# A change to a kernel

A Trainium2 kernel in Tile. Each change is traced through the code before it is run; then its result is given, and at the end why.

## The inputs

From the reference program:

~~~python
D_MODEL = 2048
BATCH = 1
SEQ = 512
DEPTH = 1
CHUNK = 64
D_MIX = D_MODEL
D_CONV = D_MIX // 2
CONV_GROUPS = 16
D_RWKV = D_MIX - D_CONV
RWKV_HEAD = 64
N_RWKV_HEADS = D_RWKV // RWKV_HEAD
CONV_WIDTH = 31
D_DECAY_LORA = 64
D_AAA_LORA = 64
D_GATE_LORA = 160
N_GROUPS = 4
EXPERTS_PER_GROUP = 8
N_EXPERTS = N_GROUPS * EXPERTS_PER_GROUP
TOP_K = 2
D_EXPERT = 512
MOE_BLOCK = 128
RMS_EPS = 1e-6
LN_EPS = 1e-5
GN_EPS = 64e-5
D_IN = 2 * D_CONV + 3 * D_RWKV + D_DECAY_LORA + D_AAA_LORA + D_GATE_LORA
D_SHIFT = D_IN - 2 * D_CONV
HEAD_DIM = 64
N_Q_HEADS = D_MODEL // 128
N_KV_HEADS = 4
Q_PER_KV = N_Q_HEADS // N_KV_HEADS
ATTN_W = N_Q_HEADS * HEAD_DIM
KV_W = N_KV_HEADS * HEAD_DIM
WINDOW = 128
BLOCK = 128
SSM_W = D_MODEL // 2
GROUP = 16
N_GROUPS_2 = SSM_W // GROUP
STATE = 64
IN_SIZES = (ATTN_W, KV_W, KV_W, ATTN_W, SSM_W, SSM_W, D_MODEL, D_MODEL)
IN_W = sum(IN_SIZES)
NORM_EPS = 1e-6
_drawn_inputs = setup_inputs
def setup_inputs(seed=0):
    out = dict(first_inputs(seed))
    for name, value in second_inputs(seed + 1).items():
        if name != "x":
            out[name + "_2"] = value
    return out
def setup_inputs(seed=0):
    import zlib
    import numpy as np
    out = dict(_drawn_inputs(seed))
    spreads = {}
    factors = {'conv_ln_b': 3.121,
     'w_lora_up': 4.907,
     'k_k': 3.623,
     'gn_g': 3.386,
     'gn_b': 3.27,
     'router_group_b': 6.141,
     'router_expert_b': 5.189,
     'norm_final': 2.785,
     'norm_w_2': 8.0,
     'q_norm_w_2': 8.0,
     'k_norm_w_2': 8.0,
     'sinks_2': 30.418,
     'A_re_2': 64.0,
     'A_im_2': 64.0,
     'log_dt_2': 64.0,
     'B_re_2': 64.0,
     'B_im_2': 64.0,
     'C_re_2': 64.0,
     'C_im_2': 64.0,
     'b_glu_2': 53.397}
    for name, (base, spread) in spreads.items():
        noise = np.random.default_rng([zlib.crc32(name.encode()), seed]).standard_normal(out[name].shape)
        drawn = base * np.exp(spread * noise) if base else spread * noise
        out[name] = __import__('jax').numpy.asarray(drawn.astype(out[name].dtype))
    for name, factor in factors.items():
        out[name] = (out[name] * factor).astype(out[name].dtype)
    return out
~~~

## The kernel

This version passes the check below. Parts that the changes do not touch are left out, as marked.

~~~python
import math
from contextlib import ExitStack
import numpy as np
import concourse.bass as bass
import concourse.tile as tile
from concourse import mybir
F32 = mybir.dt.float32
F32R = mybir.dt.float32r
BF16 = mybir.dt.bfloat16
I32 = mybir.dt.int32
# ... lines 11 to 17 stand in the diff
T = 512
D = 2048
KT = 16
LC = 4
NCH = T // LC
CONV = ((), (), (0,), (), (2,), (), (4,), ())
FILL = (1, 3, 5, 6, 7)
POOL = (0, 1, 2, 4, 3)
# ... lines 26 to 34 left out
VEC2 = {"q_norm": 0, "k_norm": 1, "b_glu": 2, "D": 18, "g1": 26, "g2": 42, "gg": 58}
# ... lines 36 to 39 left out
def split(nc, x, h, l, eng=None):
    nc.scalar.activation(h, x, AF.Copy)
# ... lines 42 to 47 left out
    def tile(self, *args, **kw):
        self.n += 1
        return self.pools[(self.n - 1) // 2 % len(self.pools)].tile(*args, **kw)
def setup(k):
    nc, tc, ctx = k.nc, k.tc, k.ctx
    c = k.const = ctx.enter_context(tc.tile_pool(name="const", bufs=1))
    k.ident = c.tile([128, 128], F32, name="ident")
    nc.vector.memset(k.ident, 1.0)
    nc.gpsimd.affine_select(k.ident, k.ident, pattern=[[1, 128]], compare_op=OP.is_equal, fill=0.0, base=0,
                            channel_multiplier=-1)
# ... lines 58 to 77 left out
def weights(k, src, kts, m, key="w", eng=None):
    nc = k.nc
    raw = k.wraw.tile([128, kts, m], F32, name=key + "raw")
    k.wload = nc.sync.dma_start(raw, src)
# ... lines 82 to 85 left out
def mm3(nc, ps, ah, al, bh, bl, first, last):
    nc.tensor.matmul(ps, ah, bh, start=first, stop=False)
    nc.tensor.matmul(ps, ah, bl, start=False, stop=False)
    nc.tensor.matmul(ps, al, bh, start=False, stop=last)
def dense(k, src, act, kts, m, chunk=4, key="w", eng=None, fill=None):
# ... lines 91 to 93 left out
    for k0 in range(0, kts, chunk):
        n = min(chunk, kts - k0)
        wh, wl = weights(k, src[:, k0:k0 + n], n, m, key, eng)
# ... lines 97 to 109 left out
def rsqrt(k, pool, x, shape, out=None):
# ... lines 111 to 114 left out
    nc.scalar.activation(t, y, AF.Square)
# ... lines 116 to 120 left out
def token_rstd(k, pool, ssq, n, eps, name):
    nc = k.nc
    m = ssq.shape[1]
    r = pool.tile([128, m], F32, name=name)
    nc.vector.tensor_scalar(r, ssq, 1.0 / n, eps, op0=OP.mult, op1=OP.add)
    nc.gpsimd.tensor_tensor(r, r, k.mhalf[:, 0:m], op=OP.pow)
    return r
def phase_a(k):
# ... lines 129 to 138 left out
    for h in range(2):
        s = slice(h * 64, (h + 1) * 64)
        for i, op in enumerate((OP.is_gt, OP.is_ge)):
            nc.gpsimd.affine_select(upper[s, i], upper[s, i], pattern=[[1, 64]], compare_op=op, fill=0.0, base=0,
                                    channel_multiplier=-1)
# ... lines 144 to 159 left out
    k.psd = keep.enter_context(tc.tile_pool(name="psd", bufs=4, space=PSUM))
    psr = keep.enter_context(tc.tile_pool(name="psr", bufs=4, space=PSUM))
    tmp = keep.enter_context(tc.tile_pool(name="tmp", bufs=2, side=LEFT))
    uctx = ExitStack()
    up = uctx.enter_context(tc.tile_pool(name="u", bufs=1, side=LEFT))
    uh = up.tile([128, KT, T], F32R, name="uh")
    ul = up.tile([128, KT, T], F32R, name="ul")
    pl = [k.psd.tile([128, T], F32, name="pd") for _ in range(2)]
    with ExitStack() as s:
        xp = s.enter_context(tc.tile_pool(name="xin", bufs=4, side=RIGHT))
        acc = xp.tile([128, T], F32, name="acc", bufs=1)
        for i in range(KT):
            xt = xp.tile([128, T], F32, name="xt")
            nc.sync.dma_start(xt, a["xT"][:, i])
            g = vec(k, "norm_mix", i)
            nc.scalar.activation(uh[:, i], xt, AF.Copy, scale=g)
# ... lines 176 to 178 left out
            for ps, (wh, wl) in zip(pl, ws):
                mm3(nc, ps, wh[:, i % 4], wl[:, i % 4], uh[:, i], ul[:, i], i == 0, i == KT - 1)
            if i:
                sq = xp.tile([128, T], F32, name="xsq")
                nc.scalar.activation(sq, xt, AF.Square)
                nc.gpsimd.tensor_add(acc, acc, sq)
            else:
                nc.scalar.activation(acc, xt, AF.Square)
        pr = psr.tile([128, T], F32, name="pr")
        nc.tensor.matmul(pr, k.ones, acc, start=True, stop=True)
        nc.vector.tensor_scalar(acc, pr, 1.0 / D, 1e-6, op0=OP.mult, op1=OP.add)
        rsqrt(k, xp, acc, [128, T], R)
    un = (uh, ul)
    def shifted(ps, mi, x):
        sc = tmp.tile([128, T], F32, name="sg")
        nc.vector.tensor_mul(sc, ps, R)
        nc.scalar.activation(x, sc, AF.Copy, scale=omu[:, mi:mi + 1])
        o = VEC["mu_r"][0] + mi
        nc.vector.scalar_tensor_tensor(x[:, 1:], sc[:, 0:T - 1], k.vec[:, o:o + 1], x[:, 1:], op0=OP.mult,
                                       op1=OP.add)
        return x
    dH = tc.dram_tile([4, 128, 3 * 512], F32, name="dH")
    def w_out(half, held=None):
        mh, ml = mix[half]
        for i, n in enumerate((3, 0, 1, 2) if half else range(4)):
            ns = slice(n * 512, (n + 1) * 512)
# ... lines 205 to 211 stand in the diff
                    ts = slice(t * 128, (t + 1) * 128)
                    mm3(nc, ps[t], mh[:, j, ts], ml[:, j, ts], wh[:, 0], wl[:, 0], j == 0 and ps is not held,
# ... lines 214 to 230 stand in the diff
        sgm = tmp.tile([128, T], F32, name="sg")
        nc.vector.tensor_mul(sgm, pg, R)
        nc.scalar.activation(sgm, sgm, AF.Sigmoid)
        nc.gpsimd.tensor_mul(sgm, sgm, R)
        pv = dense(k, a["w_conv"][p, 0], un, KT, 128)
        ug = cp.tile([128, T + 30], F32, name="ug", bufs=bufs)
        nc.gpsimd.memset(ug[:, 0:30], 0.0)
        nc.vector.tensor_mul(ug[:, 30:], pv, sgm)
        return ug
    def conv_taps(p, ug):
# ... lines 241 to 248 left out
        for j in range(1, 31):
            w = k.vec[:, o + j:o + j + 1]
            if pool:
                pr = cp1.tile([128, T], F32, name="tap")
                nc.scalar.activation(pr, ug[:, j:j + T], AF.Copy, scale=w)
                nc.gpsimd.tensor_add(cv[p], cv[p], pr)
            else:
                nc.vector.scalar_tensor_tensor(cv[p], ug[:, j:j + T], w, cv[p], op0=OP.mult, op1=OP.add)
    def inverse(g):
        with tc.tile_pool(name="inv", bufs=1, side=RIGHT) as ip_:
# ... lines 259 to 268 left out
            def diagonal(src):
                w = LW[0:64]
                nc.scalar.activation(w, src.rearrange("m a b -> m b a"), AF.Copy)
                dT = tc.dram_tile([64, 32, 32], F32, name="dT")
                nc.scalar.dma_start(dT, w)
                for i in range(4):
                    q = slice(i * 16, (i + 1) * 16)
                    nc.scalar.dma_start(dg4[i * 32:(i + 1) * 32, :, i], dT[q].rearrange("g b a -> b g a"))
            def times(x):
                ps = psr.tile([128, 16, 32], F32, name="pr")
# ... lines 279 to 284 left out
            for s in range(31):
                n, m = s + 1, 31 - s
                t = it[:, 0:n * m].rearrange("p (a b) -> p a b", a=n)
                nc.vector.tensor_mul(t, X[:, 0:n, s:s + 1].to_broadcast([128, n, m]),
                                     L[:, s:s + 1, s + 1:].to_broadcast([128, n, m]))
# ... lines 290 to 297 left out
            nc.scalar.activation(ry, ps, AF.Copy)
            ps = times(ry)
            nc.scalar.activation(rx, ps, AF.Copy)
# ... lines 301 to 304 left out
    co = cctx.enter_context(tc.tile_pool(name="convo1", bufs=1, side=RIGHT))
    cp = cp1 = cctx.enter_context(tc.tile_pool(name="conv1", bufs=2, side=RIGHT))
    cv = {}
    rctx = ExitStack()
    rp = rctx.enter_context(tc.tile_pool(name="rw", bufs=2, side=RIGHT))
    r1 = rctx.enter_context(tc.tile_pool(name="r1", bufs=1, side=RIGHT))
    r2 = rctx.enter_context(tc.tile_pool(name="r2", bufs=2, side=RIGHT))
# ... lines 312 to 317 left out
    shifted(pl[0], 24, lo)
    nc.scalar.activation(lo[0:64], lo[0:64], AF.Tanh)
    sq = tmp.tile([128, T], F32, name="sq")
    shifted(pl[1], 25, sq)
    nc.scalar.activation(gd0, sq, AF.Sigmoid)
    sq = tmp.tile([128, T], F32, name="sq")
    shifted(dense(k, a["w_l2"], un, KT, 128), 26, sq)
    nc.scalar.activation(gd1, sq[0:32], AF.Sigmoid)
    dG = tc.dram_tile([8, 128, T], F32, name="dG")
    dY = tc.dram_tile([128, 8, T], F32, name="dYr")
    for p in range(8):
        cs = slice(p * 128, (p + 1) * 128)
# ... lines 330 to 336 left out
        pw = psr.tile([128, T], F32, name="pr")
        nc.tensor.matmul(pw, wa[:, 0], lo, start=True, stop=True)
        sg = r1.tile([128, T], F32, name="sg")
        nc.scalar.activation(sg, pw, AF.Sigmoid, bias=vec(k, "w0", p))
        pa = psr.tile([128, T], F32, name="pr")
# ... lines 342 to 344 left out
        nc.vector.tensor_tensor_scan(sg, resets.rearrange("p c t -> p (c t)"), sg, 0.0, op0=OP.mult, op1=OP.add)
        pt = r1.tile([128, 8, 65], F32, name="pt")
        nc.vector.memset(pt[:, :, 0:1], 1.0)
        nc.scalar.activation(pt[:, :, 1:65], c3(sg), AF.Exp, scale=-EXPC)
        ip = r1.tile([128, T], F32, name="ip")
        nc.scalar.activation(ip, sg, AF.Exp, scale=EXPC)
        nc.scalar.activation(pc[:, p], pt[:, :, 64], AF.Copy)
        kkr = r1.tile([128, T], F32, name="kkr")
        nc.scalar.activation(kkr, kx, AF.Copy, scale=vec(k, "k_k", p))
        sq = r1.tile([128, T], F32, name="sq")
        nc.scalar.activation(sq, kkr, AF.Square)
        pn = psr.tile([128, T], F32, name="pr")
        head_sums(k, pn, sq, r1, "hs")
        nc.vector.tensor_scalar(sq, pn, 1e-24, None, op0=OP.max)
# ... lines 359 to 368 left out
        pb = psr.tile([128, T], F32, name="pr")
# ... lines 370 to 375 left out
        pg = psr.tile([128, T], F32, name="pr")
# ... lines 377 to 379 left out
        nc.scalar.activation(gt, pg, AF.Copy, scale=vec(k, "gn_g", p))
# ... lines 381 to 387 left out
                ps = psr.tile([128, 4, 2, 64], F32, name="pr")
# ... lines 389 to 403 left out
            ps = psr.tile([128, 4, 128], F32, name="pr")
# ... lines 405 to 407 left out
            ps = psr.tile([128, 4, 128], F32, name="pr")
# ... lines 409 to 437 left out
    bp = sctx.enter_context(tc.tile_pool(name="bd", bufs=2, side=RIGHT))
    yp_ = sctx.enter_context(tc.tile_pool(name="yr", bufs=2, side=RIGHT))
# ... lines 440 to 442 left out
    def chunk(cc, g):
        bd = bp.tile([128, 4, 2, 5, 64], F32, name="bd", bufs=4)
        g4 = slice(4 * g, 4 * g + 4)
        lo_, hi = slice(0, 64), slice(64, 128)
# ... lines 447 to 450 left out
    def finish(y, t):
        ts = slice(t * 128, (t + 1) * 128)
        for q in range(2):
            g4 = slice(4 * q, 4 * q + 4)
            yp = y[:, g4]
            pm = psr.tile([128, 4, 128], F32, name="pr")
            nc.tensor.matmul(pm, k.blk, yp, start=True, stop=True)
            nc.vector.scalar_tensor_tensor(yp, pm, -1.0 / 64, yp, op0=OP.mult, op1=OP.add)
            sq = yp_.tile([128, 4, 128], F32, name="fsq", bufs=1)
            nc.scalar.activation(sq, yp, AF.Square)
            pv = psr.tile([128, 4, 128], F32, name="pr")
            nc.tensor.matmul(pv, k.blk, sq, start=True, stop=True)
            nc.vector.tensor_scalar(sq, pv, 1.0 / 64, 64e-5, op0=OP.mult, op1=OP.add)
            rs = rsqrt(k, tmp, sq, [128, 4, 128])
            nc.vector.tensor_mul(yp, yp, rs)
            gt = yp_.tile([128, 4, 128], F32, name="fgt", bufs=1)
            nc.scalar.dma_start(gt, dG[g4, :, ts].rearrange("a q t -> q a t"))
            bon = yp_.tile([128, 4, 128], F32, name="fbon", bufs=1)
            nc.scalar.dma_start(bon, dB[g4, :, ts].rearrange("a q t -> q a t"))
            nc.gpsimd.tensor_mul(yp, yp, gt)
            nc.gpsimd.tensor_add(yp, yp, bon)
            nc.sync.dma_start(dY[:, g4, ts], yp)
    cur = [chunk(0, g) for g in range(2)]
    for cc in range(8):
        if cc % 2 == 0:
            y = yp_.tile([128, 8, 128], F32, name="y")
        for g in range(2):
            g4 = slice(4 * g, 4 * g + 4)
            bd = cur[g]
            nxt = chunk(cc + 1, g) if cc < 7 else None
            kq = slice(0 if cc else 64, 128)
            pq = psr.tile([128, 2, 4, 64], F32, name="pr")
# ... lines 483 to 488 left out
            nc.scalar.activation(qs, pq[:, 0], AF.Copy)
            state = bd[0:64, :, :, 3]
            if nxt and cc:
                nc.vector.tensor_mul(nxt[0:64, :, :, 3], state,
                                     pc2[:, g4, :, cc:cc + 1].to_broadcast([64, 4, 2, 64]))
            if cc:
# ... lines 495 to 498 left out
                nc.scalar.activation(ys, pq[:, 1], AF.Copy)
            for h in range(2):
                hr = slice(h * 64, (h + 1) * 64)
                pu = psr.tile([64, 4, 64], F32, name="pr")
                for i in range(4):
                    nc.tensor.matmul(pu[:, i], XB[hr, (4 * g + i) * 8 + cc], qs[hr, i], start=True, stop=True)
                nc.scalar.activation(state[:, :, h], pu, AF.Copy)
            if nxt:
                ptt = psr.tile([64, 4, 2, 64], F32, name="pr")
# ... lines 508 to 514 left out
            py = psr.tile([128, 4, 64], F32, name="pr")
# ... lines 516 to 521 left out
            else:
                nc.scalar.activation(ys, py, AF.Copy)
# ... lines 524 to 526 left out
    for i, p in enumerate(FILL):
# ... lines 528 to 537 left out
    with tc.tile_pool(name="ln", bufs=1, side=LEFT) as lp:
# ... lines 539 to 542 left out
        nc.scalar.activation(mean, pm, AF.Copy, scale=1.0 / 1024)
        pv = k.psd.tile([128, T], F32, name="pd")
        for p in range(8):
            nc.vector.tensor_sub(cv[p], cv[p], mean)
            sq = lp.tile([128, T], F32, name="lsq", bufs=2)
            nc.scalar.activation(sq, cv[p], AF.Square)
            nc.tensor.matmul(pv, k.ones, sq, start=p == 0, stop=p == 7)
# ... lines 550 to 556 left out
    sctx.close()
    cpx.close()
    held = w_out(0)
    xctx.close()
    cctx.close()
    k.hctx = ExitStack()
    k.hp = k.hctx.enter_context(tc.tile_pool(name="hp", bufs=1, side=RIGHT))
    k.hT = k.hp.tile([128, KT, T], F32, name="hT")
# ... lines 565 to 575 stand in the diff
        nc.scalar.dma_start(yp, dY[:, p])
        split(nc, yp, mix[1][0][:, p], mix[1][1][:, p])
    w_out(1, held)
    mctx.close()
    keep.close()
def routing_setup(k):
# ... lines 582 to 588 stand in the diff
    k.ssq = c.tile([128, 4, 4], F32, name="ssq")
# ... lines 590 to 601 stand in the diff
                  + [("down", j) for j in range(4)] for e in (p, p + 1)])
    ready = []
    k.loads = 0
    def slot(left=False):
        i = k.loads % sum(NW)
        k.loads += 1
        return W[int(left or i >= NW[0])].tile([128, 4 * 512], F32, name="w")
    def ahead(n=1, most=sum(NW)):
        for _ in range(min(n, most - len(ready))):
            n = next(order)
            ready.append(load(slot(n[1] == "down" and n[0] >= 30), *n))
    def take(*x):
        if not ready:
# ... lines 615 to 637 stand in the diff
    c = k.bc
    hT, lg = k.hT, k.lg
    dX = k.dX = tc.dram_tile([KT, 128, T], F32, name="dX1")
    iota = c.tile([128, 64], F32, name="iota")
    nc.gpsimd.iota(iota, pattern=[[1, 64]], base=1, channel_multiplier=0, allow_small_or_imprecise_dtypes=True)
    ramp = c.tile([128, 8], F32, name="ramp")
    nc.gpsimd.iota(ramp, pattern=[[-1, 8]], base=8, channel_multiplier=0, allow_small_or_imprecise_dtypes=True)
    one16 = c.tile([128, 128], BF16, name="one16")
    nc.gpsimd.memset(one16, 1.0)
    tri16 = c.tile([128, 128], BF16, name="tri16")
    nc.gpsimd.affine_select(tri16, one16, pattern=[[1, 128]], compare_op=OP.is_gt, fill=0.0, base=0,
# ... lines 649 to 661 stand in the diff
    ps0 = ctx.enter_context(tc.tile_pool(name="b_ps0", bufs=1, space=PSUM))
    ps1 = ctx.enter_context(tc.tile_pool(name="b_ps1", bufs=2, space=PSUM))
    ps2 = ctx.enter_context(tc.tile_pool(name="b_ps2", bufs=4, space=PSUM))
    def slots(rank, cols):
        n = rank.shape[2]
        oh = bf.tile([128, 4, n, 64], F32, name="oh")
        nc.vector.tensor_tensor(oh, iota[:, None, None, :].to_broadcast([128, 4, n, 64]),
                                rank[:, :, :, None].to_broadcast([128, 4, n, 64]), op=OP.is_equal)
        pi = ps2.tile([128, cols.shape[2]], F32, name="pb")
        for t in range(4):
            nc.tensor.matmul(pi[0:64 * n], oh[:, t].rearrange("q a s -> q (a s)"), cols[:, t], start=t == 0, stop=t == 3)
# ... lines 673 to 682 stand in the diff
            q = slice(i * 64, (i + 1) * 64)
            nc.vector.tensor_copy(info[q], pi[q, 3 * i:3 * i + 2])
        return info
# ... lines 686 to 702 stand in the diff
        oht = bp.tile([128, 4, 128], F32R, name="oht")
        nc.scalar.activation(oht[0:m], po[0:m], AF.Copy)
        return xT, info, oht
    with ExitStack() as s:
        rt = s.enter_context(tc.tile_pool(name="rt", bufs=1, side=LEFT))
        def tile_(sh, name):
            return rt.tile([128] + sh, F32, name=name)
        ssq = tile_([4], "ssqt")
        nc.vector.reduce_sum(ssq, k.ssq, axis=AX.X)
        r = token_rstd(k, rt, ssq, D, 1e-6, "rstd1")
        nc.vector.tensor_mul(lg, lg, r[:, :, None].to_broadcast([128, 4, 36]))
        nc.vector.tensor_add(lg, lg, k.rb[:, None, :].to_broadcast([128, 4, 36]))
        def first_max(x, n, rampn, nm):
            m = tile_([4], nm + "m")
            nc.vector.reduce_max(m, x, axis=AX.X)
            e = tile_([4, n], nm + "e")
            nc.vector.tensor_tensor(e, x, m[:, :, None].to_broadcast([128, 4, n]), op=OP.is_equal)
            nc.vector.tensor_mul(e, e, rampn[:, None, :].to_broadcast([128, 4, n]))
            m_ = tile_([4], nm + "n")
            nc.vector.reduce_max(m_, e, axis=AX.X)
            nc.vector.tensor_tensor(e, e, m_[:, :, None].to_broadcast([128, 4, n]), op=OP.is_equal)
            return m, e
        gl = lg[:, :, 0:4]
        el = lg[:, :, 4:36].rearrange("q t (g e) -> q t g e", g=4)
        gm, sel = first_max(gl, 4, ramp[:, 0:4], "g")
        pr = tile_([4, 4, 8], "pr")
        nc.vector.tensor_mul(pr, el, sel[:, :, :, None].to_broadcast([128, 4, 4, 8]))
        eg = tile_([4, 8], "eg")
        nc.vector.reduce_sum(eg, pr.rearrange("q t g e -> q t e g"), axis=AX.X)
# ... lines 732 to 737 left out
        nc.vector.tensor_add(both, oh1, oh2)
        sb = sel[:, :, :, None].to_broadcast([128, 4, 4, 8])
        nc.vector.tensor_mul(M, sb, both[:, :, None, :].to_broadcast([128, 4, 4, 8]))
        m3 = M.rearrange("q t g e -> q t (g e)")
        pk = ps2.tile([128, 4, 32], F32, name="pb")
        for t in range(4):
            for i in range(t):
# ... lines 745 to 754 stand in the diff
            nc.scalar.activation(ex, ex, AF.Exp)
            pg = tile_([4], "pg")
            nc.vector.reduce_sum(pg, ex, axis=AX.X)
            nc.vector.reciprocal(pg, pg)
            g1, g2, x2 = tile_([4], "g1"), tile_([4], "g2"), tile_([4], "x2")
            nc.vector.tensor_sub(x2, m2, m1)
            nc.scalar.activation(x2, x2, AF.Exp)
# ... lines 762 to 765 left out
            nc.vector.tensor_mul(oh1, oh1, g1[:, :, None].to_broadcast([128, 4, 8]))
            nc.vector.tensor_mul(oh2, oh2, g2[:, :, None].to_broadcast([128, 4, 8]))
            nc.vector.tensor_add(oh1, oh1, oh2)
            nc.vector.tensor_mul(G2[:, :, :, 0].rearrange("q t (g e) -> q t g e", g=4), sb,
                                 oh1[:, :, None, :].to_broadcast([128, 4, 4, 8]))
            nc.vector.tensor_copy(G2[:, :, :, 1], r[:, :, None].to_broadcast([128, 4, 32]))
            pk = ps2.tile([128, 32], F32, name="pb")
            for t in range(4):
                nc.tensor.matmul(pk, one16, m3[:, t], start=t == 0, stop=t == 3)
            nc.vector.tensor_copy(cnt, pk)
# ... lines 776 to 789 stand in the diff
        for j0 in range(0, KT, 4):
            for wi, which in enumerate(("gate", "up")):
                ws = [load(e, which, j0 // 4) for e in es]
                for j in range(4):
                    for i, w in enumerate(ws):
                        q = slice(i * 64, (i + 1) * 64)
                        nc.tensor.matmul(pgu[wi][q], xT[:, j0 + j, q], w[:, j * 512:(j + 1) * 512],
                                         start=j0 + j == 0, stop=j0 + j == KT - 1)
        if then is not None:
            then()
# ... lines 800 to 808 stand in the diff
        hidT = bp.tile([128, 4, 128], F32, name="hidT", bufs=1)
        nc.scalar.activation(hidT[:, :, nq], ph[:, :, nq], AF.Copy)
        post = last() if last is not None else None
        for n in range(4):
            py = ps1.tile([128, 512], F32, name="py")
            ws = [load(e, "down", n) for e in es]
            for j in range(4):
                for i, w in enumerate(ws):
                    q = slice(i * 64, (i + 1) * 64)
                    nc.tensor.matmul(py[q], hidT[:, j, q], w[:, j * 512:(j + 1) * 512], start=j == 0, stop=j == 3)
            yh = bp.tile([128, 512], F32R, name="yh")
            yl = bp.tile([128, 512], F32R, name="yl")
            nc.scalar.activation(yh[nq], py[nq], AF.Copy, scale=info[nq, 0:1])
            nc.vector.scalar_tensor_tensor(yl[nq], py[nq], info[nq, 0:1], yh[nq], op0=OP.mult, op1=OP.subtract)
            for f in range(4 * n, 4 * n + 4):
                ps = ps2.tile([128, T], F32, name="pb")
                fs = slice((f % 4) * 128, (f % 4) * 128 + 128)
                og = oht[nq].rearrange("q t s -> q (t s)")
                nc.tensor.matmul(ps, yh[nq, fs], og, start=True, stop=False)
                nc.tensor.matmul(ps, yl[nq, fs], og, start=False, stop=True)
                nc.vector.tensor_add(hT[:, f], hT[:, f], ps)
                if post is not None:
                    post(f)
    def prep(p):
        fr[p] = turned(*ready.pop(p))
    def overflow():
# ... lines 835 to 838 left out
        with tc.If(most > 64):
            rank = c.tile([128, 4, 32], F32, name="rank")
            nc.vector.tensor_copy(rank, rankM)
            with tc.For_i(0, T // 64 - 1):
# ... lines 843 to 846 left out
                with tc.For_i(0, 32) as e:
                    left = nc.values_load(ci[0:1, bass.ds(e, 1)], min_val=0, max_val=T)
                    with tc.If(left > 0):
                        re = bp.tile([128, 4, 1], F32, name="re")
                        nc.vector.tensor_copy(re, rank[:, :, bass.ds(e, 1)])
                        ge = bp.tile([128, 4, 1, 3], F32, name="ge")
                        nc.vector.tensor_copy(ge, G2[:, :, bass.ds(e, 1)])
                        main(*turned(*first(re, ge)), (e,), load1)
    def last():
        k.bctx.close()
        k.uctx = ExitStack()
        up = k.uctx.enter_context(tc.tile_pool(name="u2", bufs=1, side=RIGHT))
        u = k.u = up.tile([128, KT, T], F32R, name="u2h"), up.tile([128, KT, T], F32R, name="u2l")
        def post(f):
            g = col(k, "g2", f)
            nc.scalar.activation(u[0][:, f], hT[:, f], AF.Copy, scale=g)
            nc.vector.scalar_tensor_tensor(u[1][:, f], hT[:, f], g, u[0][:, f], op0=OP.mult, op1=OP.subtract)
        return post
    k.ahead(NW[1])
# ... lines 866 to 872 stand in the diff
             last if p == 15 and upto != "b" else None)
        if p == BREAK:
            k.ahead(sum(NW), sum(NW) - 1)
            overflow()
    ctx.close()
    if upto == "b":
        k.bctx.close()
def ssm_weights(k, psr):
    nc, tc, a = k.nc, k.tc, k.a
    k.dWin = tc.dram_tile([2, 128, 32, 128], F32, name="dWin")
    k.dCst = tc.dram_tile([2, 128, 32, 128], F32, name="dCst")
    k.dK = tc.dram_tile([32, 128, LC, 2, 16], F32, name="dK")
    NG = 8
    with ExitStack() as s:
# ... lines 887 to 892 left out
        for g in range(2):
            nc.scalar.dma_start(dt[g * 64:(g + 1) * 64], a["log_dt"][g:g + 1].to_broadcast([64, 32]))
# ... lines 895 to 898 left out
        V = nc.vector
        ts, tt, stt = V.tensor_scalar, V.tensor_tensor, V.scalar_tensor_tensor
        q, r, e = new("q"), new("r"), new("e")
        def nearest(o, x, f):
            ts(o, x, f, MAGIC, op0=OP.mult, op1=OP.add)
            ts(o, o, -MAGIC, None, op0=OP.add)
        def poly(o, x, cs):
            ts(o, x, cs[0], cs[1], op0=OP.mult, op1=OP.add)
            for c_ in cs[2:]:
                tt(o, o, x, op=OP.mult)
                ts(o, o, c_, None, op0=OP.add)
        inv = [1.0 / math.factorial(i) for i in range(9)]
        ts(dt, dt, -150.0, 150.0, op0=OP.max, op1=OP.min)
# ... lines 912 to 915 left out
        ts(q, q, 127.0, 0.0, op0=OP.add, op1=OP.max)
        ts(q, q, 255.0, None, op0=OP.min)
        qi = p1.tile([128, 32], I32, name="qi")
        V.tensor_copy(qi, q)
        ts(qi, qi, 23, None, op0=OP.logical_shift_left)
# ... lines 921 to 923 left out
        ts(r, x, -20.0, 20.0, op0=OP.max, op1=OP.min)
        ts(r, r, 1.0 / 64, None, op0=OP.mult)
        poly(e, r, inv[7:0:-1])
        tt(e, e, r, op=OP.mult)
        for _ in range(6):
            ts(r, e, 2.0, None, op0=OP.add)
# ... lines 930 to 932 left out
        nearest(q, th, 1.0 / (2 * math.pi))
        for cst in TWO_PI:
            stt(th, q, -cst, th, op0=OP.mult, op1=OP.add)
        ts(th, th, -PI_IN, PI_IN, op0=OP.max, op1=OP.min)
# ... lines 937 to 941 left out
        ts(mag, e, 1.0, None, op0=OP.add)
# ... lines 943 to 947 left out
        ts(pw[1][0], nr, 1.0, None, op0=OP.add)
# ... lines 949 to 970 left out
        for n in range(2, LC + 1):
            pw.append((new("p%dr" % n), new("p%di" % n)))
# ... lines 973 to 975 left out
        ts(k.a4[:, 1, 0], pw[LC][1], -1.0, None, op0=OP.mult)
        V.tensor_copy(k.a4[:, 1, 1], pw[LC][1])
        pk = psr.tile([128, 32, 16], F32, name="pr")
        for g0 in range(0, 32, NG):
            gs = slice(g0, g0 + NG)
            def b16(t):
                return tuple(y[:, gs, None].to_broadcast([128, NG, 16]) for y in t)
            def pair(name):
                return new(name + "r", (NG, 16)), new(name + "i", (NG, 16))
            B, C = pair("B"), pair("C")
            for i, n in enumerate(("re", "im")):
                nc.scalar.dma_start(B[i], a["B_" + n][:, gs])
                nc.scalar.dma_start(C[i], a["C_" + n][:, gs])
            aB = [pair("aB0")]
            cmul(aB[0], B, b16(cf), nc.gpsimd)
            nCi = new("nCi", (NG, 16))
            ts(nCi, C[1], -1.0, None, op0=OP.mult)
            for n in range(1, LC):
                aB.append(pair("aB%d" % n))
                cmul(aB[n], aB[0], b16(pw[n]), nc.gpsimd)
            cA = []
            for n in range(1, LC + 1):
                t = pair("cA%d" % n)
                cmul(t, C, b16(pw[n]), nc.gpsimd)
                ts(t[1], t[1], -1.0, None, op0=OP.mult)
                cA.append(t)
# ... lines 1002 to 1016 left out
                    ps = psr.tile([128, 4, 128], F32, name="pr")
# ... lines 1018 to 1034 left out
def phase_c(k, out):
# ... lines 1036 to 1047 left out
    k.psd = Turns([ctx.enter_context(tc.tile_pool(name="psd%d" % i, bufs=2, space=PSUM)) for i in (2, 3)])
    psr = ctx.enter_context(tc.tile_pool(name="psr2", bufs=3, space=PSUM))
    pss = ctx.enter_context(tc.tile_pool(name="pss2", bufs=1, space=PSUM))
    tmp = ctx.enter_context(tc.tile_pool(name="tmp2", bufs=2, side=LEFT))
    u = k.u
    with tc.tile_pool(name="nrm", bufs=2, side=LEFT) as np_:
        acc = [np_.tile([128, T], F32, name="acc%d" % i, bufs=1) for i in range(2)]
        for f in range(KT):
            sq = np_.tile([128, T], F32, name="nsq", bufs=4) if f else acc[0]
# ... lines 1057 to 1063 left out
        for x, r, e in ((acc[1], R, 1e-12), (acc[0], R1, 1e-6)):
            pr = psr.tile([128, T], F32, name="pr")
# ... lines 1066 to 1080 left out
    def qk_norm(x, n, sc):
        sq = tmp.tile([128, T], F32, name="sq")
        nc.scalar.activation(sq, x, AF.Square)
        pn = psr.tile([128, T], F32, name="pr")
        nc.tensor.matmul(pn, k.blk, sq, start=True, stop=True)
# ... lines 1086 to 1098 left out
    for i in range(2):
# ... lines 1100 to 1102 left out
        pt = psr.tile([128, 4, 128], F32, name="pr")
# ... lines 1104 to 1165 left out
        nc.gpsimd.affine_select(m, m, pattern=[[sgn, 128]], compare_op=op, fill=0.0, base=0, channel_multiplier=-sgn)
# ... lines 1167 to 1176 left out
                psc = psr.tile([128, 2, 2, 128], F32, name="pr")
# ... lines 1178 to 1196 left out
            pT = psr.tile([128, 2, 2, 128], F32, name="pr")
# ... lines 1198 to 1204 left out
            po = psr.tile([128, 2, 128], F32, name="pr")
# ... lines 1206 to 1214 left out
    def parked(n, m):
        d = tc.dram_tile([m, 128, T], F32, name="d" + n)
        for i in range(m):
            ps = dense(k, a[n][i], u, KT, 128)
            o = tmp.tile([128, T], F32, name="us")
# ... lines 1220 to 1228 left out
    def parked_load(d, i, name):
        x = tmp.tile([128, T], F32, name=name)
# ... lines 1231 to 1233 left out
    for i in range(8):
        yt = tmp.tile([128, LC, NCH], F32, name="yt")
        nc.scalar.dma_start(yt, dY[i * 128:(i + 1) * 128])
        ut = tmp.tile([128, LC, NCH], F32, name="kt")
        for g in range(4):
            nc.scalar.dma_start(ut[g * 32:(g + 1) * 32], dU[4 * i + g].rearrange("(j q) c -> q j c", j=LC))
        nc.vector.scalar_tensor_tensor(yt, ut, col(k, "D", i), yt, op0=OP.mult, op1=OP.add)
        gt = tmp.tile([128, T], F32, name="sq")
# ... lines 1242 to 1254 left out
    yp = ctx2.enter_context(tc.tile_pool(name="ysp", bufs=1, side=RIGHT))
    ys = (yp.tile([128, 8, T], F32R, name="ys_h"), yp.tile([128, 8, T], F32R, name="ys_l"))
    for i in range(8):
        sz = parked_load(dZ[i], i, "kt")
        nc.scalar.activation(sz, sz, AF.Silu)
        pb = dense(k, a["w_glu"][1, i], ge, 8, 128)
        sg = tmp.tile([128, T], F32, name="sq")
        nc.scalar.activation(sg, pb, AF.Sigmoid, bias=col(k, "b_glu", 8 + i))
        nc.vector.tensor_mul(sz, sz, sg)
        pa = dense(k, a["w_glu"][0, i], ge, 8, 128)
        yv = tmp.tile([128, T], F32, name="yt")
# ... lines 1266 to 1271 left out
    for i in range(KT):
        sa = parked_load(dGa[i], i, "sq")
# ... lines 1274 to 1278 left out
        pb = dense(k, a["w_ssm"][i], ys, 8, 128)
        nc.vector.tensor_mul(sb, sb, pb)
        nc.vector.tensor_add(sa, sa, sb)
        split(nc, sa, mh[:, i], ml[:, i])
    for f in range(KT):
        ps = dense(k, a["w_out2"][f], (mh, ml), KT, 128)
        xr = tmp.tile([128, T], F32, name="us")
        nc.scalar.dma_start(xr, k.dX[f])
        nc.vector.scalar_tensor_tensor(xr, xr, col(k, "g1", f), R1, op0=OP.mult, op1=OP.mult)
        nc.vector.tensor_add(xr, xr, ps)
        nc.sync.dma_start(out[f * 128:(f + 1) * 128], xr)
    ctx2.close()
    ctx.close()
def body(nc, tc, a, outs, upto="all"):
    with ExitStack() as ctx:
# ... lines 1294 to 1297 left out
        if upto == "a":
            ctx.callback(k.hctx.close)
            ctx.callback(k.bctx.close)
            for f in range(KT):
                nc.sync.dma_start(outs["out"][f * 128:(f + 1) * 128], k.hT[:, f])
            return
        phase_b(k, upto)
        if upto == "b":
            ctx.callback(k.hctx.close)
            for f in range(KT):
                nc.sync.dma_start(outs["out"][f * 128:(f + 1) * 128], k.hT[:, f])
            return
        phase_c(k, outs["out"])
def cols(w, kt):
    return np.ascontiguousarray(w.reshape(kt, 128, -1).transpose(1, 0, 2))
def layout(i):
    f = {n: np.asarray(v) for n, v in i.items()}
# ... lines 1315 to 1317 left out
    o["xT"] = np.ascontiguousarray(x.T.reshape(16, 128, T).transpose(1, 0, 2))
    sm = f["shift_mu"][0]
    lv = np.zeros((3, 128), np.float32)
    lv[0], lv[1], lv[2] = sm[3072:3200], sm[3200:3328], np.tile(sm[3328:3360], 4)
    v = {"mu_r": sm[:1024], "mu_k": sm[1024:2048], "mu_v": sm[2048:3072], "mu_l": lv, "r_k": f["r_k"][0]}
    parts = []
    for n, (_, w) in VEC.items():
        if n == "conv_dw":
            parts.append(f[n][0].reshape(31, 8, 128).transpose(2, 1, 0).reshape(128, 248))
        else:
            parts.append(np.asarray(v[n] if n in v else f[n][0]).reshape(w, 128).T)
    o["vec"] = np.ascontiguousarray(np.concatenate(parts, 1))
    w = f["w_in"][0]
    wt = cols(w, 16)
    def tl(c0, n, m=128):
        return np.ascontiguousarray(wt[:, :, c0:c0 + n * m].reshape(128, 16, n, m).transpose(2, 0, 1, 3))
    o["w_conv"] = np.ascontiguousarray(np.stack([tl(0, 8), tl(1024, 8)], 1))
    o["w_rkv"] = np.ascontiguousarray(np.stack([tl(2048, 8), tl(3072, 8), tl(4096, 8)], 1))
    o["w_l0"], o["w_l1"], o["w_l2"] = tl(5120, 1)[0], tl(5248, 1)[0], np.ascontiguousarray(np.tile(tl(5376, 1, 32)[0], 4))
    up = np.zeros((8, 128, 2, 128), np.float32)
    up[:, 0:64, 0] = f["w_lora_up"][0].reshape(64, 8, 128).transpose(1, 0, 2)
    up[:, 64:128, 1] = f["a_lora_up"][0].reshape(64, 8, 128).transpose(1, 0, 2)
    gl = f["g_lora_up"][0]
    o["lora_up"], o["g_lora"] = up, gl
    wo = f["w_out"][0].reshape(2, 8, 128, 4, 512)
    o["w_out"] = np.ascontiguousarray(wo.transpose(0, 3, 1, 2, 4))[:, :, :, :, None]
    rw = np.concatenate([f["router_group_w"][0], f["router_expert_w"][0]], 1)
    def rows(w):
# ... lines 1346 to 1355 stand in the diff
         g["D_skip"].reshape(8, 128).T, f["norm_final"].reshape(16, 128).T, g["norm_w"].reshape(16, 128).T], 1))
    o["sinks"] = g["sinks"][None]
    w2 = cols(g["w_in"], 16)
    c0 = 0
    for n, w in (("w_q", 8), ("w_k", 2), ("w_v", 2), ("w_ag", 8), ("w_u", 8), ("w_z", 8), ("w_ga", 16), ("w_gs", 16)):
        o[n] = np.ascontiguousarray(w2[:, :, c0:c0 + w * 128].reshape(128, 16, w, 128).transpose(2, 0, 1, 3))
        c0 += w * 128
    def tiles(w, kt):
        n = w.shape[1] // 128
        return np.ascontiguousarray(w.reshape(kt, 128, n, 128).transpose(2, 1, 0, 3))
    o["w_attn"], o["w_ssm"] = tiles(g["w_attn_proj"], 8), tiles(g["w_ssm_proj"], 8)
    gl = tiles(g["w_glu"], 8)
    o["w_glu"] = gl.reshape(2, 8, 128, 8, 128)
    o["w_out2"] = tiles(g["w_out"], 16)
    for n in ("A_re", "A_im"):
        o[n] = np.ascontiguousarray(g[n].reshape(32, 2, 64).transpose(1, 2, 0).reshape(128, 32))
    o["log_dt"] = np.ascontiguousarray(g["log_dt"].reshape(32, 2).T)
    for n in ("B_re", "B_im"):
        o[n] = np.ascontiguousarray(g[n].reshape(32, 2, 64, 16).transpose(1, 2, 0, 3).reshape(128, 32, 16))
    for n in ("C_re", "C_im"):
        o[n] = np.ascontiguousarray(g[n].reshape(32, 2, 16, 64).transpose(1, 3, 0, 2).reshape(128, 32, 16))
    return o
def kernel(**inputs):
    import concourse.bacc as bacc
    from concourse.bass_utils import run_bass_kernel_spmd
    arrays = {n + "_dram": np.ascontiguousarray(v) for n, v in layout(inputs).items()}
# ... lines 1382 to 1384 left out
    out = nc.dram_tensor("out_dram", (D, T), F32, kind="ExternalOutput").ap()
# ... lines 1386 to 1388 left out
    return np.ascontiguousarray(r.results[0]["out_dram"].T).reshape(1, T, D)
~~~

## The check

Each version is built for the chip and then run in the instruction-level simulator with its race detector on. The run must end, and the outputs must be finite and agree with the reference within bounds. A version can fail by a data race, a semaphore race, a deadlock, NaN or inf, wrong values, a read of memory that it has not written, or a refusal by the build. The simulator fills memory that was never written with NaN and refuses most reads of bytes that still belong to an earlier tile. Tile gives a tile its slot at its first write; tiles of one tag take their slots in the order in which the code first writes them, while other ready work may be reordered; a deadlock over slots is found when the kernel is built. The race detector takes semaphore waits and drains, with what follows from them, as order. Queue order serves between TensorE's matmuls and transposes, except in the row-tile case below; on another engine it does not order a compute instruction's write after an earlier compute instruction's read, whatever the distance. It also counts as data races, when nothing orders them, two engines on one PSUM bank and 32-partition quadrant, reads included; two matmuls from different row tiles of one tiling mode into one bank and quadrant; and two Pool instructions in which different Q7 cores both read or both write the same 16 partitions, the cores being counted from each operand's start partition. A wait on an engine's compute instruction covers its earlier compute instructions. Most reads of SBUF or PSUM bytes last written under another tensor's name are refused, padding included.

## Change 1, to the kernel above

~~~diff
--- before.py
+++ after.py
@@ -11,7 +11,7 @@
 AF = mybir.ActivationFunctionType
 OP = mybir.AluOpType
 AX = mybir.AxisListType
-NW = (7, 7)
+NW = (11, 5)
 BREAK = 7
 LEFT, RIGHT = "left", "right"
 PSUM = bass.MemoryType.PSUM
@@ -205,7 +205,7 @@
             ps = held if half and n == 3 else [k.psd.tile([128, T], F32, name="pd") for _ in range(4)]
             for j in range(8):
                 wh, wl = weights(k, a["w_out"][half, n, j], 1, 512, eng=None if half else nc.gpsimd)
-                if half and (j == 7 or i and j == 3):
+                if half and (j == 7 or i and j % 2):
                     with tc.issue_after(k.wload.ins):
                         k.ahead(1, NW[0])
                 for t in range(4):
@@ -214,17 +214,19 @@
                         j == 7 and (half == 1 or n < 3))
             if not half and n == 3:
                 return ps
+            xrs = []
             for t in range(4):
                 xr = (rm if half else cm).tile([128, 512], F32, name="xr", bufs=4)
                 ts = slice(t * 128, (t + 1) * 128)
                 nc.scalar.dma_start(xr, dH[t, :, ns] if half and n < 3 else a["x"][ts, ns])
                 nc.vector.tensor_add(xr, xr, ps[t])
                 if half:
-                    routed(k, psr, tmp, xr, n, t, i == 0)
-                    if i == 3:
-                        nc.gpsimd.dma_start(k.dH[ts], k.hq[:, t].rearrange("q j p -> q (j p)"))
+                    nc.gpsimd.dma_start(k.dH[ts, ns], xr)
+                    xrs.append(xr)
                 else:
                     nc.sync.dma_start(dH[t, :, ns], xr)
+            if half:
+                routed(k, psr, tmp, xrs, n, i)
     cctx, cpx = ExitStack(), ExitStack()
     def conv_gate(p, bufs):
         pg = dense(k, a["w_conv"][p, 1], un, KT, 128)
@@ -565,11 +567,11 @@
     routing_setup(k)
     mctx.close()
     rm = mctx.enter_context(tc.tile_pool(name="mixr", bufs=1, side=RIGHT))
-    k.hq = rm.tile([128, 4, KT, 128], F32, name="hq")
     k.dH = tc.dram_tile([T, D], F32, name="dTok")
     k.rw = rm.tile([128, KT, 36], F32, name="rw")
+    k.lgT = tmp.tile([128, T], F32, name="sg")
     nc.scalar.dma_start(k.rw, a["router_w"])
-    nc.vector.tensor_mul(k.rw, k.rw, k.gf[:, 1, :, None].to_broadcast([128, KT, 36]))
+    nc.vector.tensor_mul(k.rw, k.rw, k.gf[:, :, None].to_broadcast([128, KT, 36]))
     mix.append((rm.tile([128, 8, T], F32R, name="mixr_h"), rm.tile([128, 8, T], F32R, name="mixr_l")))
     for p in range(8):
         yp = tmp.tile([128, T], F32, name="sq")
@@ -582,7 +584,7 @@
     nc, tc, a = k.nc, k.tc, k.a
     k.bctx = ExitStack()
     c = k.bc = k.bctx.enter_context(tc.tile_pool(name="b_const", bufs=1, side=RIGHT))
-    k.gf = c.tile([128, 2, KT], F32, name="gf")
+    k.gf = c.tile([128, KT], F32, name="gf")
     nc.scalar.dma_start(k.gf, a["norm_ffn"])
     k.rb = c.tile([128, 36], F32, name="rb")
     nc.scalar.dma_start(k.rb, a["router_b"].to_broadcast([128, 36]))
@@ -590,12 +592,7 @@
     k.lg = c.tile([128, 4, 36], F32, name="lg")
     W = [k.bctx.enter_context(tc.tile_pool(name="expw", bufs=NW[0], side=RIGHT))]
     def load(w, e, which, j):
-        src = a["expert_w_" + which][bass.ds(e, 1)]
-        if which == "down":
-            nc.sync.dma_start(w.rearrange("p (j n) -> p j n", j=4),
-                              src.rearrange("o (p j) n -> (o p) j n", j=4)[:, :, j * 512:(j + 1) * 512])
-        else:
-            nc.sync.dma_start(w, src.rearrange("o (p j) f -> (o p) (j f)", j=KT)[:, j * 2048:(j + 1) * 2048])
+        nc.sync.dma_start(w, a["expert_w_" + which][bass.ds(e, 1), j].rearrange("o p f -> (o p) f"))
         return w
     order = iter([(e, which, j) for p in range(0, 32, 2)
                   for which, j in [(w, j) for j in range(KT // 4) for w in ("gate", "up")]
@@ -615,23 +612,40 @@
             ahead()
         return ready.pop(0)
     k.W, k.load, k.ahead, k.take, k.slot = W, load, ahead, take, slot
-def routed(k, psr, tmp, x, n, t, first):
+def routed(k, psr, tmp, xs, n, i):
     nc = k.nc
-    nc.vector.tensor_copy(k.hq[:, t, :, n * 32:(n + 1) * 32], x.rearrange("q (p j) -> q j p", j=KT))
-    pt = psr.tile([128, 4, 128], F32, name="pr")
-    for j in range(4):
-        nc.tensor.transpose(pt[:, j], x[:, j * 128:(j + 1) * 128], k.ident)
-    ht = k.hT[:, 4 * n:4 * n + 4, t * 128:(t + 1) * 128]
-    nc.scalar.activation(ht, pt, AF.Copy)
-    pl = psr.tile([128, 36], F32, name="pr")
-    for j in range(4):
-        nc.tensor.matmul(pl, ht[:, j], k.rw[:, 4 * n + j], start=j == 0, stop=j == 3)
-    if first:
-        nc.vector.tensor_copy(k.lg[:, t], pl)
+    for t, x in enumerate(xs):
+        pt = psr.tile([128, 4, 128], F32, name="pr")
+        for j in range(4):
+            nc.tensor.transpose(pt[:, j], x[:, j * 128:(j + 1) * 128], k.ident)
+        ht = k.hT[:, 4 * n:4 * n + 4, t * 128:(t + 1) * 128]
+        if i == 3 and t % 2:
+            nc.vector.tensor_copy(ht, pt)
+        else:
+            nc.scalar.activation(ht, pt, AF.Copy)
+    if i < 3:
+        pl = psr.tile([128, T], F32, name="pr")
+        for j in range(4):
+            nc.tensor.matmul(pl[0:36], k.rw[:, 4 * n + j], k.hT[:, 4 * n + j], start=j == 0, stop=j == 3)
+        if i == 0:
+            nc.scalar.activation(k.lgT[0:36], pl[0:36], AF.Copy)
+        else:
+            nc.vector.tensor_add(k.lgT[0:36], k.lgT[0:36], pl[0:36])
+        if i == 2:
+            pl = psr.tile([128, 4, 36], F32, name="pr")
+            for t in range(4):
+                nc.tensor.transpose(pl[:, t], k.lgT[0:36, t * 128:(t + 1) * 128], k.ident[0:36, 0:36])
+            nc.scalar.activation(k.lg, pl, AF.Copy)
     else:
-        nc.vector.tensor_add(k.lg[:, t], k.lg[:, t], pl)
-    sq = tmp.tile([128, 512], F32, name="sq")
-    nc.scalar.activation(sq, x, AF.Square, accum_out=k.ssq[:, t, n:n + 1])
+        pl = psr.tile([128, 4, 36], F32, name="pr")
+        for t in range(4):
+            for j in range(4):
+                nc.tensor.matmul(pl[:, t], k.hT[:, 4 * n + j, t * 128:(t + 1) * 128], k.rw[:, 4 * n + j],
+                                 start=j == 0, stop=j == 3)
+        nc.vector.tensor_add(k.lg, k.lg, pl)
+    for t, x in enumerate(xs):
+        sq = tmp.tile([128, 512], F32, name="sq")
+        nc.scalar.activation(sq, x, AF.Square, accum_out=k.ssq[:, t, n:n + 1])
 def phase_b(k, upto):
     nc, tc, a = k.nc, k.tc, k.a
     ctx = k.bctx2 = ExitStack()
@@ -649,13 +663,15 @@
                             channel_multiplier=-1)
     G2 = c.tile([128, 4, 32, 3], F32, name="G2")
     tok = c.tile([128, 4, 1], F32, name="tok")
-    nc.gpsimd.iota(tok, pattern=[[128, 4], [0, 1]], base=0, channel_multiplier=1,
+    nc.gpsimd.iota(tok, pattern=[[128, 4], [0, 1]], base=-T, channel_multiplier=1,
                    allow_small_or_imprecise_dtypes=True)
     nc.gpsimd.tensor_copy(G2[:, :, :, 2], tok.to_broadcast([128, 4, 32]))
     rankM = c.tile([128, 4, 32], F32, name="rankM")
     cnt = c.tile([128, 32], F32, name="cnt")
     cmax = c.tile([128, 1], I32, name="cmax")
-    xgp = k.bctx.enter_context(tc.tile_pool(name="xgp", bufs=2, side=RIGHT))
+    xgp = k.bctx.enter_context(tc.tile_pool(name="xgp", bufs=1, side=RIGHT))
+    xg = xgp.tile([128, D], F32, name="xg")
+    nc.gpsimd.memset(xg, 0.0)
     bf = ctx.enter_context(tc.tile_pool(name="b_front", bufs=2, side=LEFT))
     bp = ctx.enter_context(tc.tile_pool(name="b_work", bufs=2, side=LEFT))
     k.W.append(ctx.enter_context(tc.tile_pool(name="expw2", bufs=NW[1], side=LEFT)))
@@ -673,10 +689,9 @@
         return oh, pi
     def fetch(tokens, m):
         ix = bp.tile([128, 1], I32, name="ix", bufs=4)
-        nc.vector.tensor_copy(ix[0:m], tokens)
-        xg = xgp.tile([128, D], F32, name="xg")
-        nc.gpsimd.indirect_dma_start(xg[0:m], None, k.dH[:, :], bass.IndirectOffsetOnAxis(ap=ix[0:m, 0:1], axis=0))
-        return xg
+        nc.vector.tensor_scalar(ix[0:m], tokens, float(T), None, op0=OP.add)
+        nc.gpsimd.indirect_dma_start(xg[0:m], None, k.dH[:, :], bass.IndirectOffsetOnAxis(ap=ix[0:m, 0:1], axis=0),
+                                     bounds_check=T - 1, oob_is_err=False)
     def details(pi, n):
         info = bp.tile([128, 2], F32, name="info", bufs=4)
         for i in range(n):
@@ -686,17 +701,17 @@
     def first(rank, gates):
         n = rank.shape[2]
         oh, pi = slots(rank, gates.rearrange("q t e three -> q t (e three)"))
-        xg = fetch(pi[0:64 * n, 2:3], 64 * n)
-        return oh, details(pi, n), xg
-    def turned(oh, info, xg):
+        fetch(pi[0:64 * n, 2:3], 64 * n)
+        return oh, details(pi, n)
+    def turned(oh, info):
         m = 64 * oh.shape[2]
-        xT = bf.tile([128, KT, 128], F32, name="xT")
+        xT = bf.tile([128, KT, 128], F32, name="xT", bufs=1)
         for j0 in range(0, KT, 4):
             ps = ps2.tile([128, 4, 128], F32, name="pb")
             for j in range(4):
                 nc.tensor.transpose(ps[:, j, 0:m], xg[0:m, (j0 + j) * 128:(j0 + j + 1) * 128], k.ident[0:m, 0:m])
             nc.vector.tensor_mul(xT[:, j0:j0 + 4, 0:m], ps[:, :, 0:m],
-                                 k.gf[:, 0, j0:j0 + 4, None].to_broadcast([128, 4, m]))
+                                 k.gf[:, j0:j0 + 4, None].to_broadcast([128, 4, m]))
         po = ps2.tile([128, 4, 128], F32, name="pb")
         for t in range(4):
             nc.tensor.transpose(po[0:m, t], oh[:, t].rearrange("q a s -> q (a s)"), k.ident)
@@ -745,10 +760,8 @@
                 nc.tensor.matmul(pk[:, t], one16, m3[:, i], start=i == 0, stop=False)
             nc.tensor.matmul(pk[:, t], tri16, m3[:, t], start=t == 0, stop=True)
         ranked = nc.vector.scalar_tensor_tensor(rankM, pk, 1.0, m3, op0=OP.add, op1=OP.mult)
-        early = []
-        for p in range(2):
-            oh, pi = slots(rankM[:, :, 2 * p:2 * p + 2], tok)
-            early.append((oh, fetch(pi[:, 0:1], 128)))
+        oh, pi = slots(rankM[:, :, 0:2], tok)
+        fetch(pi[:, 0:1], 128)
         with tc.issue_after(ranked.ins):
             ex = tile_([4, 4], "ex")
             nc.vector.tensor_sub(ex, gl, gm[:, :, None].to_broadcast([128, 4, 4]))
@@ -776,14 +789,11 @@
             cm = tile_([1], "cm")
             nc.vector.reduce_max(cm, cnt, axis=AX.X)
             nc.vector.tensor_copy(cmax, cm)
-        for p, (oh, xg) in enumerate(early):
-            pi = ps2.tile([128, 6], F32, name="pb")
-            for t in range(4):
-                nc.tensor.matmul(pi, oh[:, t].rearrange("q a s -> q (a s)"),
-                                 G2[:, t, 2 * p:2 * p + 2].rearrange("q e three -> q (e three)"), start=t == 0,
-                                 stop=t == 3)
-            early[p] = oh, details(pi, 2), xg
-    ready = dict(enumerate(early))
+        pi = ps2.tile([128, 6], F32, name="pb")
+        for t in range(4):
+            nc.tensor.matmul(pi, oh[:, t].rearrange("q a s -> q (a s)"),
+                             G2[:, t, 0:2].rearrange("q e three -> q (e three)"), start=t == 0, stop=t == 3)
+        ready = {0: (oh, details(pi, 2))}
     def main(xT, info, oht, es, load=k.take, then=None, last=None):
         nq = slice(0, 64 * len(es))
         pgu = [ps0.tile([128, 512], F32, name=n) for n in ("pgate", "pup")]
@@ -800,9 +810,8 @@
         sl = bf.tile([128, 512], F32, name="sl", bufs=1)
         nc.scalar.activation(sl[nq], pgu[0][nq], AF.Silu, scale=info[nq, 1:2])
         hid = bf.tile([128, 4, 128], F32, name="hid", bufs=1)
-        nc.vector.scalar_tensor_tensor(hid[nq].rearrange("q j p -> q p j"),
-                                       pgu[1][nq].rearrange("q (p j) -> q p j", j=4), info[nq, 1:2],
-                                       sl[nq].rearrange("q (p j) -> q p j", j=4), op0=OP.mult, op1=OP.mult)
+        nc.vector.scalar_tensor_tensor(hid[nq].rearrange("q j p -> q (j p)"), pgu[1][nq], info[nq, 1:2], sl[nq],
+                                       op0=OP.mult, op1=OP.mult)
         ph = ps2.tile([128, 4, 128], F32, name="pb")
         for j in range(4):
             nc.tensor.transpose(ph[:, j, nq], hid[nq, j], k.ident[nq, nq])
@@ -866,7 +875,7 @@
     fr = {}
     prep(0)
     for p in range(16):
-        if 0 < p < 15:
+        if p < 15:
             pair = slice(2 * p + 2, 2 * p + 4)
             ready[p + 1] = first(rankM[:, :, pair], G2[:, :, pair])
         main(*fr.pop(p), (2 * p, 2 * p + 1), k.take, (lambda: prep(p + 1)) if p < 15 else None,
@@ -1346,10 +1355,13 @@
         return w.reshape(16, 128, -1).transpose(1, 0, 2)
     o["router_w"] = np.ascontiguousarray(rows(rw))
     nf = f["norm_ffn"][0]
-    o["norm_ffn"] = np.ascontiguousarray(np.stack([nf.reshape(128, 16), rows(nf)[:, :, 0]], 1))
+    o["norm_ffn"] = np.ascontiguousarray(rows(nf)[:, :, 0])
     o["router_b"] = np.concatenate([f["router_group_b"], f["router_expert_b"]], 1)
-    for n in ("gate", "up", "down"):
-        o["expert_w_" + n] = f["expert_w_" + n][0]
+    for n in ("gate", "up"):
+        o["expert_w_" + n] = np.ascontiguousarray(
+            f["expert_w_" + n][0].reshape(32, 4, 4, 128, 512).transpose(0, 1, 3, 2, 4)).reshape(32, 4, 128, 2048)
+    o["expert_w_down"] = np.ascontiguousarray(
+        f["expert_w_down"][0].reshape(32, 4, 128, 4, 512).transpose(0, 3, 2, 1, 4)).reshape(32, 4, 128, 2048)
     g = {n[:-2]: f[n] for n in f if n.endswith("_2")}
     o["vec2"] = np.ascontiguousarray(np.concatenate(
         [np.tile(g["q_norm_w"], 2)[:, None], np.tile(g["k_norm_w"], 2)[:, None], g["b_glu"].reshape(16, 128).T,
~~~

### Trace

1. Hunks in order.
 - `NW`: (7,7) to (11,5), the depths of `expw` (RIGHT) and `expw2` (LEFT), 8 KiB per slot.
 - `w_out`: more `k.ahead` calls. Each `xr` goes to `k.dH[ts, ns]`, and `routed` runs once per `n` on four tiles.
 - Setup: `hq` (32 KiB) removed, `lgT` taken from `tmp` tag `sg`, `gf` becomes [128,16].
 - `load`: plain contiguous rows of a [32,4,128,2048] array.
 - `routed`: logits transposed as [36,512] for i<3, direct for i=3; PSUM tag `pr`.
 - Phase B: `tok` base -512, a single `xg` with memset, a bounds-checked gather, `xT` with `bufs=1`, one early pair instead of two, `hid` in natural order, `if p < 15`.
 - `layout`: new expert and norm orders.

2. Prefetch count. At i=0 only j=7 fires, one call. At i=1..3, j=1,3,5,7 fire, twelve calls, so 13 in all. `min(n, most - len(ready))` with `most`=11 stops at 11. `k.loads` runs 0..10, so `i >= NW[0]` is false and only `W[0]` is indexed, which is the only pool then. In phase B `k.ahead(NW[1])` adds 5, i=11..15, after `k.W.append`. Consistent.

3. Space. Phase A: `expw` grows by 32 KiB and `hq` gives back 32 KiB. Phase B: pools go 112 to 128 KiB, `xgp` 16 to 8, `xT` 16 to 8, for a zero sum. `gf` shrinks by 64 bytes. No growth.

4. Weight layout. Gate: d = a*512 + b*128 + p is stored as [e,a,p,b*512+f]. `main` multiplies `xT[:, j0+j]`, whose partition p is column (j0+j)*128+p of `xg`, by `w[:, j*512:...]` from `load(e, which, j0//4)`. The d values match. `gf[p,j]` = nf[j*128+p], also matching in `k.rw`. Down: f = j*128+p, d = n*512+m, stored [e,n,p,j,m]; `hid` flat index j*128+p agrees with `hidT[:, j]`. The values line up.

5. `routed`, i=0 (n=3). Four `pt` banks are transposed, copied to `ht`, then `pl[0:36]` = rw.T @ hT, [36,512], one bank. ScalarE writes `lgT[0:36]`. i=1 and i=2 add into it. At i=2, four transposes with `k.ident[0:36, 0:36]` give `pl[:, t]` [128,36], and ScalarE writes all of `k.lg` before i=3 adds to it. Every `lgT` read stays within the 36 written partitions. Operands are legal: K=36, fp32 output, one PSUM input per VectorE add.

6. i=3 puts four accumulation groups in one bank, and each `start=j == 0` clears the bank's bits. Could group t=1 open while t=0 is unfinished, given that `ht` comes from two engines? The Trainium skill's PSUM page says the second `first_mm` would turn the first group's later adds into overwrites. In the code the groups are consecutive, and TensorE accesses to one bank keep queue order under Tile, so each closes before the next opens. Data of closed groups survives, since only bits are cleared.

7. `xr` has four slots. `routed` for i precedes the next i's first `xr` write in the code, and its readers (transposes, Square, the gpsimd DMA) need nothing later. No cycle there.

8. The gather. A filled slot gives tok-512, and +512 restores 0..511. An empty slot sums to 0 and becomes 512, above `bounds_check=T - 1`, so its row is skipped. Skipped rows hold the memset zeros or an older token's finite values. `info` is 0 in both columns there, so Silu(0)·0 contributes 0. The early pair uses `tok` alone with `pi[:, 0:1]`; each one-hot column belongs to one expert, so this works. No unwritten read.

9. `xg` as one tile: `prep(0)` reads it, then p=0 `first` overwrites it for pair 1 (tracked WAR), and `prep(1)` reads it inside `main`. The order read, write, read holds for a middle p and for p=14.

10. `xT` with `bufs=1`. Can two tiles of this tag be live at once? Ordinary trip, p=0: `main` issues all gate/up matmuls on xT(0), and only then `then()` runs `prep(1)`, whose `turned` writes xT(1). xT(0) has no later reader, so one slot serves. The same holds for p=6: xT(7) is written after xT(6)'s last matmul.

11. The trip p=7 = `BREAK`. `main(*fr.pop(7), ...)` calls `prep(8)`, and `fr[8]` now holds xT(8), written into the one slot. Its readers are the gate/up matmuls of `main` at p=8. Then comes `if p == BREAK:` ... `overflow()`, before p=8. Inside, `main(*turned(*first(re, ge)), (e,), load1)` calls `turned` again, which runs `bf.tile([128, KT, 128], F32, name="xT", bufs=1)` and writes it with `nc.vector.tensor_mul(xT[:, j0:j0 + 4, 0:m], ...)`.

12. Could that first write get a slot? It needs xT(8) released, which waits for `main(8)`'s matmuls. Could those be hoisted ahead of overflow? They write `pgate`/`pup` from `ps0` with `bufs=1`, and overflow's `main` writes the same tags earlier in the code; those overflow matmuls need overflow's `xT`. The body also sits under `tc.If(most > 64)`, scheduled as one unit. So overflow's xT waits on main(8), and main(8) waits on overflow's pgate. The cycle is closed. Before the change, two `xT` slots held xT(8) and overflow's tile.

13. Does the condition save it at run time? `most > 64` is a runtime value, and the body is scheduled whatever it turns out to be, so the slot is demanded at build. Lines 835 to 838 and 843 to 846 are not printed; the printed call to `turned` and the printed position of `overflow()` suffice.

14. Other tags in overflow: `oht` comes from `bp` with two slots, one held by fr[8] and one free. `info` has four. `oh` has two, with its reader in `turned`. `xg` is free after `prep(8)`. Expert slots: ready is capped at 15 of 16, leaving one for the round-robin index. Only `xT` is short.

15. Last pair: eight `down` tiles go LEFT into five slots. They are written in order and consumed in the same order, so this only stalls.

16. Weighing: layouts, logits, gather and space all hold. The one fault is step 12's slot cycle on `xT`, present on every schedule and found when the kernel is built, ahead of any value check. The forecast is a deadlock.

Verdict before the run: it deadlocks (chance of passing: 8 in 100).

### Result

The version deadlocked.

~~~text
DeadlockException: Deadlock detected!
Tile w_11161 (needed by I-11162, InstDMACopy from kernel.py::595) is waiting for a slot of tag 'w' (without tag= or offset=, a tile's tag is its name) of pool 'expw' (bufs=11); all of that tag's slots are held by w_10790, w_10792, w_10794, w_10796, w_10798, w_10800, w_10802, w_10804, w_10806, w_10808, w_10810.
Tile xT_10899 (needed by I-10835, BassTileConditionalBlock from kernel.py::848) is waiting for a slot of tag 'xT' (without tag= or offset=, a tile's tag is its name) of pool 'b_front' (bufs=1); all of that tag's slots are held by xT_10615.
If the tiles on a line above must be live at the same time, raise bufs= for their tag or give some of them another tag.
  line 1398, in kernel: with tile.TileContext(nc, schedule_with_timeline_sim=True) as tc:
~~~

## Trying a fix

Step 12 found it: xT_10899, wanted by conditional block I-10835, meets `b_front`'s single slot held by xT_10615; w_11161 waits behind. Pair 8's `first` and `prep` must follow `overflow()`; another `xT` slot costs 8 KiB, and moving `prep` alone exposes `xg`.

~~~diff
--- before.py
+++ after.py
@@ -876,12 +876,14 @@
     prep(0)
     for p in range(16):
-        if p < 15:
-            pair = slice(2 * p + 2, 2 * p + 4)
+        pair = slice(2 * p + 2, 2 * p + 4)
+        if p < 15 and p != BREAK:
             ready[p + 1] = first(rankM[:, :, pair], G2[:, :, pair])
-        main(*fr.pop(p), (2 * p, 2 * p + 1), k.take, (lambda: prep(p + 1)) if p < 15 else None,
+        main(*fr.pop(p), (2 * p, 2 * p + 1), k.take, (lambda: prep(p + 1)) if p < 15 and p != BREAK else None,
              last if p == 15 and upto != "b" else None)
         if p == BREAK:
             k.ahead(sum(NW), sum(NW) - 1)
             overflow()
+            ready[p + 1] = first(rankM[:, :, pair], G2[:, :, pair])
+            prep(p + 1)
     ctx.close()
     if upto == "b":
~~~

At `overflow()` only xT(7) precedes the block's tile, and its readers are finished gate and up matmuls, so the slot comes free. Pair 8 then gathers into `xg` after overflow's last transposes and takes `xT` after overflow's matmuls. No space is added; 15 weights stay ahead, with one slot over. The remaining risk is a value, race or slot fault elsewhere that the stopped build hid, likely small since the trace's other checks hold up. Chance of passing: 77 in 100.

The patched version passed the check.

The run confirms that moving pair 8's `first` and `prep` behind `overflow()` ends the deadlock, and the check met no second fault; the page does not show whether the drawn inputs enter the `most > 64` branch, and the patched version was not run on a chip. The patch cures the fault for the check and keeps `bufs=1`. It gives up overlapping pair 8's gather and transposes with `main` at p=7. "must follow" is too strong: a second slot, if 8 KiB can be found for it, should also end the conflict, though that was not run.

## Why change 1 failed

By the check's text, Tile gives a slot at the first write, in code order. A slot returns only after the last access to its tile, and an `If` is scheduled as one unit, so its tiles cannot wait for a reader that itself waits for the block. Pair 8's gate and up matmuls are such readers: they write `pgate` and `pup`, whose single slots the block's `main` takes first. Before the change, the pool's default of two slots held pair 8's tile and overflow's together.

On a chip. The build stops while the instructions are being ordered, so no program exists and nothing reaches a chip.

The trace in hindsight. The forecast of a deadlock was right. Steps 11 and 12 decided it, and step 13 holds too: the build asks for the block's slot whatever the runtime value.

Step 14 ends "Only `xT` is short", while the message prints a second starved tag, `w`. The patched version leaves the weight pools alone and passes, so that wait was a consequence. Steps 13 and 14 rest partly on left-out lines, such as those of `most` and `load1`. The try also takes it that the left-out lines of `overflow` touch neither `xg` nor `xT`.

To carry over. When a change gives a tag fewer slots, list every place that first-writes the tag, conditional blocks included, and check that at each one a slot comes free without waiting for a reader that itself waits for that write or for the block that holds it.
